# A change to a kernel

A Trainium2 kernel in raw Bass. Each change is traced through the code before it is run; then its result is given, and at the end why.

## The inputs

From the reference program:

~~~python
D_MODEL = 1024
BATCH = 1
SEQ = 512
DEPTH = 1
D_MIX = D_MODEL
ATTN_HEAD_DIM = 64
ATTN_HEADS = (D_MIX // 2) // ATTN_HEAD_DIM
ATTN_KV_HEADS = 2
ATTN_WIDTH = ATTN_HEADS * ATTN_HEAD_DIM
ATTN_KV_WIDTH = ATTN_KV_HEADS * ATTN_HEAD_DIM
WINDOW = 128
BLOCK = 128
ROPE_THETA = 10000.0
GLA_HEADS = 4
GLA_WIDTH = D_MIX - ATTN_WIDTH
GLA_DV = GLA_WIDTH // GLA_HEADS
GLA_DK = GLA_DV // 2
GLA_QK_WIDTH = GLA_HEADS * GLA_DK
GLA_GATE_RANK = 16
GLA_GATE_TAU = 16.0
GLA_CHUNK = 64
D_FF = 2816
PLE_DIM = 256
EPS = 1e-6
IN_SIZES = (ATTN_WIDTH, ATTN_KV_WIDTH, ATTN_KV_WIDTH,
            GLA_QK_WIDTH, GLA_QK_WIDTH, GLA_WIDTH, GLA_GATE_RANK, GLA_WIDTH)
D_IN = sum(IN_SIZES)
DEPTH_2 = 2
MEM_LEN = 256
BLOCK_Q = 128
CONV_W = 3
CONV_CH = D_MODEL // 2
DIFF_HEADS = 4
DIFF_HEAD_DIM = 64
DIFF_V_DIM = 2 * DIFF_HEAD_DIM
DIFF_QK = DIFF_HEADS * 2 * DIFF_HEAD_DIM
DIFF_WIDTH = DIFF_HEADS * DIFF_V_DIM
EVEN_IN = 3 * CONV_CH + 2 * DIFF_QK + DIFF_WIDTH
SB_HEADS = 16
def setup_inputs(seed=0):
    out = dict(first_inputs(seed))
    for name, value in second_inputs(seed + 1).items():
        if name != "x":
            out[name + "_2"] = value
    return out
def setup_inputs(seed=0):
    import zlib
    import numpy as np
    out = dict(_drawn_inputs(seed))
    spreads = {}
    factors = {'q_norm': 8.0,
     'k_norm': 7.386,
     'attn_sinks': 8.0,
     'ple_gate_norm': 4.704,
     'norm_xattn_2': 8.0,
     'norm_mem_2': 8.0,
     'norm_ffn_2': 3.997,
     'even_q_gain_2': 7.149,
     'even_k_gain_2': 7.4,
     'even_subln_2': 6.174,
     'x_q_gain_2': 8.0,
     'x_k_gain_2': 8.0}
    for name, (base, spread) in spreads.items():
        noise = np.random.default_rng([zlib.crc32(name.encode()), seed]).standard_normal(out[name].shape)
        drawn = base * np.exp(spread * noise) if base else spread * noise
        out[name] = __import__('jax').numpy.asarray(drawn.astype(out[name].dtype))
    for name, factor in factors.items():
        out[name] = (out[name] * factor).astype(out[name].dtype)
    return out
~~~

## The kernel

This version passes the check below. Parts that the changes do not touch are left out, as marked.

~~~python
from contextlib import ExitStack
import concourse.bass as bass
import numpy as np
from concourse import mybir
P = 128
SEQ = 512
D = 1024
KT = D // P
DFF = 2816
FT = DFF // P
EPS = 1e-6
NEG = -1e30
TILES = 16
SLAB = TILES * P
NB = SEQ // P
MEM = 256
# ... lines 17 to 23 left out
MLP_SLABS = sum(GROUPS) + DOWN * len(GROUPS)
MIX1_SLABS = 10
MIX1_FIRST = 6
# ... lines 27 to 31 left out
AT_MIX1 = AT_MLP1 + MLP_SLABS
# ... lines 33 to 45 left out
M1C = 2 * SEQ + P + 2 * P
LAM0 = 0.8 - 0.6
SLIDE_ITEMS = [(t, b) for t in range(4) for b in range(NB)]
DIFF_ITEMS = [(h, b) for h in range(4) for b in range(NB)]
CROSS_ITEMS = [(h, half) for h in range(4) for half in range(2)]
# ... lines 51 to 55 left out
CROSS_BESIDE = [("keys", 1), ("values", 1), ("keys", 2), ("keys", 3), ("half", 2), ("half", 2), ("half", 3), ("half", 3)]
CROSS_SUMS = {1: (1, False), 3: (2, True), 4: (3, False)}
CROSS_ENDS = {0: 6, 1: 7, 2: 8, 3: 9, 5: 10, 7: 11}
# ... lines 59 to 66 stand in the diff
    at, ends, i = {}, {}, 0
    for c, n in enumerate(steps):
        for q in range(4):
            at.setdefault(i + q * n // 4, []).append(4 * c + q)
        i += n
        ends[i - 1] = c
    return at, ends
def cut_at(t, kb):
# ... lines 75 to 81 stand in the diff
    for name, n in sizes:
        out[name] = at
# ... lines 84 to 94 left out
    def done(self, sem):
        k = sem.name
        self.n[k] = self.n.get(k, 0) + 1
        self.eng.wait_ge(sem, self.i * self.per.get(k, 0) + self.n[k])
# ... lines 99 to 106 left out
def build(nc, wstream, gains, conv_w, lam_in, base, rope, later, gla_masks, alibi, gate_up,
          x_in, p_in, mem_in, out):
    ctx = ExitStack()
    with ctx:
        def sb(name, shape, dt=FP32, scope=ctx):
            return scope.enter_context(nc.sbuf_tensor(name, shape, dt))
        def sem(name):
            return ctx.enter_context(nc.semaphore(name))
# ... lines 115 to 126 left out
        ident, ones, halves = cbase[:, 0, :], cbase[:, 1, :], cbase[:, 2, :]
        g_sb = sb("g_sb", [P, GAINS])
        stat = sb("stat", [P, 32])
        sq = sb("sq", [P, 2, SEQ])
        rs = sb("rs", [P, 2, SEQ])
# ... lines 132 to 137 left out
        tmp = sb("tmp", [P, SEQ])
        def gcol(name, k=0, n=1):
            return g_sb[:, GAIN[name] + k:GAIN[name] + k + n]
# ... lines 141 to 150 left out
        with ExitStack() as s:
            m1_gq = sb("m1_gq", [P, 2, SEQ], FP32, s)
            m1_gk = sb("m1_gk", [P, 2, SEQ], FP32, s)
# ... lines 154 to 179 stand in the diff
            rs_emb = sb("rs_emb", [P, SEQ], FP32, s)
        with ExitStack() as s:
# ... lines 182 to 184 left out
            ev_v = sb("ev_v", [P, NB, SEQ], FP32, s)
# ... lines 186 to 207 left out
        ps = ctx.enter_context(nc.psum_tensor("ps", [P, 8, SEQ], FP32))
# ... lines 209 to 217 left out
        acc_free = sem("acc_free")
# ... lines 219 to 223 left out
        op_ready = sem("op_ready")
# ... lines 225 to 233 left out
        tile_ready = sem("tile_ready")
# ... lines 235 to 239 left out
        v_step = sem("v_step")
# ... lines 241 to 250 left out
        slide_copied = sem("slide_copied")
# ... lines 252 to 254 left out
        z_ready = sem("z_ready")
        soft_ready = sem("soft_ready")
# ... lines 257 to 266 stand in the diff
        gl_s_ready = sem("gl_s_ready")
        gl_o_ready = sem("gl_o_ready")
# ... lines 269 to 285 left out
        aux = {k: sem("landed_" + k) for k in
               ["m1_c", "gup", "gl_mask", "p", "bias", "lam", "mem0", "mem1", "taps0", "taps1", "od_mask"]}
        out_written = sem("out_written")
# ... lines 289 to 296 stand in the diff
        def acc(c, j):
            return ps[:, pair_of(c) + j, :]
# ... lines 299 to 301 left out
        def scores_of(it, j, w):
            return ps[:, 4 + 2 * (it % 2) + j, 0:w]
# ... lines 304 to 309 stand in the diff
            return ap.unsqueeze(1).to_broadcast([ap.shape[0], n, ap.shape[1]])
        block = ctx.enter_context(nc.Block())
# ... lines 312 to 361 left out
        def _(pe):
# ... lines 363 to 444 left out
            def mlp(at):
                def up(c, off=0, wait=None, pieces=False):
                    to_features(c, off, wait=wait, pieces=pieces)
                def down(c, size, off, h):
                    for d in range(DOWN):
                        if c + d == SLABS - 1:
                            by_halves(c + d, size)
                        else:
                            to_features(c + d, off, h_hi, h_lo, size, wait=(h_ready, h) if d == 0 else None)
                up(at, wait=(op_ready, n["op"]), pieces=(at == 0))
# ... lines 455 to 467 left out
            def project(at, heads=0):
                for d in range(DOWN):
                    to_features(at + d, wait=(op_ready, n["op"]) if d == 0 else None, last=(d == DOWN - 1),
                                meanwhile=heads if d == 0 else 0)
                n["op"] += KT
            def quarter_features(c, q):
                if q == 0:
                    start_slab(c)
                j = q // 2
                for k in range(KT // 2 * (q % 2), KT // 2 * (q % 2 + 1)):
                    w = slice((j * KT + k) * P, (j * KT + k + 1) * P)
                    mm_(acc(c, j), w_hi[:, c % 4, w], op_hi[:, k, :], start=(k == 0), stop=False)
                    mm_(acc(c, j), w_hi[:, c % 4, w], op_lo[:, k, :], start=False, stop=False)
                    mm = mm_(acc(c, j), w_lo[:, c % 4, w], op_hi[:, k, :], start=False, stop=(k == KT - 1))
                if q == 3:
                    mm.then_inc(slab_done, 1)
# ... lines 484 to 490 stand in the diff
                for k in range(KT):
                    xh, xl = op_hi[:, k, r * P:(r + 1) * P], op_lo[:, k, r * P:(r + 1) * P]
# ... lines 493 to 497 left out
            def attention(slabs, items, score_parts, p_blocks, outputs, turn_banks, between):
                i0, N, T = n["it"], len(items), len(turn_banks)
                pe.wait_ge(rs_used, n["job"])
                pe.wait_ge(acc_free, slabs + 2)
                for i in range(N + 2):
                    if i < N:
                        if i >= 2:
                            pe.wait_ge(e_ready, i0 + i - 1)
                        parts = score_parts(i, *items[i])
# ... lines 507 to 531 left out
            to_features(c, wait=(op_ready, n["op"]))
# ... lines 533 to 538 left out
            pe.wait_ge(aux["m1_c"], 16)
# ... lines 540 to 559 left out
            def slide_scores(i, t, b):
                lo = max(b - 1, 0) * P
                w = (b + 1) * P - lo
                return [(ps[:, 4 + 2 * (i % 2) + j, 0:w], m1_q[64 * j:64 * j + 64, t, b * P:(b + 1) * P],
# ... lines 564 to 570 stand in the diff
                w = 2 if b else 1
                if b == 0 and t >= 1:
                    pe.wait_ge(slide_copied, t)
# ... lines 574 to 583 left out
            attention(AT_MIX1 + MIX1_FIRST, SLIDE_ITEMS, slide_scores, slide_blocks, slide_out, [2],
                      slide_between)
            pe.wait_ge(slide_copied, 4)
            pe.wait_ge(e_ready, n["it"])
            def gl_products(l):
                q, k = (m1_gq, m1_gk) if l == 0 else (gl_q, gl_k)
# ... lines 590 to 597 stand in the diff
                                o = (2 * b + t) * P
                                at = slice((2 * bp + b) * P, (2 * bp + b + 1) * P)
# ... lines 600 to 647 stand in the diff
            start_slab(c)
            pe.wait_ge(p_cut, 2)
            for o in range(KT):
                if o >= 2:
                    pe.wait_ge(tile_ready, TILES_PLE + o - 1)
# ... lines 653 to 659 left out
            to_features(AT_PLE + 1, wait=(op_ready, n["op"]))
# ... lines 661 to 665 left out
            for d in range(4):
                to_features(c + d, wait=(op_ready, n["op"]) if d == 0 else None)
# ... lines 668 to 696 left out
            def cross(at, layer):
# ... lines 698 to 700 left out
                def project_keys(h):
# ... lines 702 to 707 left out
                    for k in range(KT):
                        if h == 0:
                            pe.wait_ge(mem_ready, KT * layer + k + 1)
                        for j in range(2):
                            o, w = ps[:, keys, j * MEM:(j + 1) * MEM], slice((j * KT + k) * P, (j * KT + k + 1) * P)
                            mm_(o, w_hi[:, c % 4, w], cr_mhi[:, k, :], start=(k == 0 and j == 0), stop=False,
                                skip_group_check=True)
                            mm_(o, w_hi[:, c % 4, w], cr_mlo[:, k, :], start=False, stop=False,
                                skip_group_check=True)
                            mm = mm_(o, w_lo[:, c % 4, w], cr_mhi[:, k, :], start=False, stop=(k == KT - 1),
                                     skip_group_check=True)
# ... lines 719 to 862 left out
        def _(act):
            done = Signals(act).done
            n = {"sq": 0, "job": 0, "tile": 0, "it": 0, "h": 0, "conv": 0, "summed": 0, "xsq": 0, "norm": 0,
                 "used": 0}
            f_ = nc.scalar.activation
            def high(c, off=0, half=0):
                if c >= SLABS:
                    return
                act.wait_ge(w_landed[c % 2], 16 * half + 16 * (c // 2))
                if c >= 4:
                    act.wait_ge(slab_done, off + (c - 3))
                elif c == 3:
                    act.wait_ge(slab_done, off + 1)
                f_(w_hi[:, c % 4, :], w_raw[:, c % 2, :], ACT.Copy).then_inc(w_hi_ready, 1)
            def logs_and_exps():
                nc.scalar.preload_act_table_set("natural_log_exp_and_others")
            def load(name, dst, src):
                act.dma_start(dst, src).then_inc(aux[name], 16)
            def square(src):
                if n["sq"] >= 2:
                    act.wait_ge(sq_summed, n["sq"] - 1)
                f_(sq[:, n["sq"] % 2, 0:src.shape[1]], src, ACT.Square).then_inc(sq_ready, 1)
                n["sq"] += 1
            def square_made(src, slab=None):
                if slab is not None:
                    act.wait_ge(acc_free, slab + 3)
                else:
                    n["tile"] += 1
                    act.wait_ge(tile_ready, n["tile"])
                square(src)
# ... lines 893 to 942 left out
            def inverse_rms_x(row=rs_x, columns=rs_col[:, 0:NB]):
# ... lines 944 to 951 left out
                for dst, _ in pairs:
                    ins = f_(dst, dst, ACT.Exp, scale=-0.5)
                ins.then_inc(rs_x_ready, 1)
            def mlp(at, conv=False):
# ... lines 956 to 958 left out
                def finish_up(c, f, i):
# ... lines 960 to 969 left out
                    else:
                        act.wait_ge(scaled_ready, 8 * i + (n["h"] + f + 1))
                        f_(sil[:, c % 2, :], sil[:, c % 2, :], ACT.Silu).then_inc(sil_ready, 1)
# ... lines 973 to 989 left out
            def exponentials(it, s, width, sinks=None):
                act.wait_ge(m_ready, it + 1)
                st = 16 * (it % 2)
                for j in range(2):
                    o = s[:, it % 2, j, 0:width]
                    ins = f_(o, scores_of(it, j, width), ACT.Exp, bias=stat[:, st + 2 + j:st + 3 + j], scale=0.125,
                             accum_out=stat[:, st + 4 + j:st + 5 + j])
                    if sinks is not None:
                        ins = f_(stat[:, st + 6 + j:st + 7 + j], gcol("sinks", sinks + j), ACT.Exp,
                                 bias=stat[:, st + 2 + j:st + 3 + j])
                ins.then_inc(e_ready, 1)
            def copy_turned(it, pt, width, banks):
                act.wait_ge(pt_ready, it + 1)
                if it - n["it"] >= 2:
# ... lines 1004 to 1016 stand in the diff
            def high_piece(c, q):
                act.wait_ge(piece_landed[c][q], 16)
                f_(piece_of_slab(w_hi[:, c, :], q), piece_of_slab(w_raw[:, c, :], q), ACT.Copy
                   ).then_inc(piece_hi_ready if q < PIECES - 1 else w_hi_ready, 1)
            logs_and_exps()
            for q in range(PIECES):
# ... lines 1023 to 1026 left out
                for k in range(2 * q, 2 * q + 2):
                    f_(op_hi[:, k, :], x[:, k, :], ACT.Copy, scale=gcol("ffn1", k)).then_inc(op_hi_ready, 1)
# ... lines 1029 to 1034 left out
            f_(ident_r[:], ident, ACT.Copy).then_inc(ident_ready, 1)
# ... lines 1036 to 1043 left out
            act.wait_ge(aux["m1_c"], 16)
            f_(m1_band[:], m1_c[:, 2 * SEQ + P:M1C], ACT.Copy).then_inc(band_ready, 1)
# ... lines 1046 to 1061 left out
            f_(sp, m1_la[:].rearrange("p a n -> p (a n)"), ACT.Abs).then_inc(a_step, 1)
            done(a_step)
            f_(sp, sp, ACT.Exp, scale=-1.0).then_inc(a_step, 1)
            done(a_step)
            f_(sp, sp, ACT.Ln, bias=1.0).then_inc(soft_ready, 1)
# ... lines 1067 to 1095 stand in the diff
            norm_x("ffn2", AT_MLP2, False)
            load("p", pl_p[:].rearrange("p a n -> p (a n)"), p_in)
            mlp(AT_MLP2)
            norm_x("ple_gate", AT_PLE, True)
            high(AT_PLE + 3)
            for k in range(KT):
                if k < KT - 1:
                    n["tile"] += 1
                    act.wait_ge(tile_ready, n["tile"])
# ... lines 1105 to 1110 left out
            def gate(d):
                for j in range(2):
                    act.wait_ge(gate_scaled, 2 * d + j + 1)
                    f_(pl_g[:, j, :], pl_g[:, j, :], ACT.Sigmoid).then_inc(gated, 1)
# ... lines 1115 to 1124 left out
            act.wait_ge(aux["bias"], 16)
            for h in range(4):
                ins = f_(ev_bias[:, h, :], ev_s[:, h // 2, h % 2, :], ACT.Copy)
            ins.then_inc(bias_ready, 1)
# ... lines 1129 to 1244 left out
        def _(dve):
# ... lines 1246 to 1255 left out
            def operand(k, src):
                cut(src, op_hi[:, k, :], op_lo[:, k, :], op_ready)
                n["op"] += 1
            def apply(dst, src, gain, cols=SEQ, last=True):
                dve.wait_ge(rs_ready, n["job"] + 1)
                ins = v.scalar_tensor_tensor(dst, src, gain, rs[:, n["job"] % 2, 0:cols], ALU.mult, ALU.mult)
                if last:
                    ins.then_inc(rs_used, 1)
                    done(rs_used)
                    n["job"] += 1
                else:
                    ins.then_inc(v_step, 1)
                    done(v_step)
# ... lines 1269 to 1322 left out
            def keep(c, dsts, scale=None):
                dve.wait_ge(slab_done, c + 1)
                for j, dst in enumerate(dsts):
                    rows = dst.shape[0]
                    if scale is None:
                        ins = v.tensor_tensor(dst, acc(c, j)[0:rows, :], rs_x[0:rows, :], ALU.mult)
                    else:
                        ins = v.scalar_tensor_tensor(dst, acc(c, j), scale, rs_x[:], ALU.mult, ALU.mult)
                    if j == len(dsts) - 1:
                        ins.then_inc(acc_free, 1)
                        done(acc_free)
                    else:
                        ins.then_inc(v_step, 1)
                        done(v_step)
            def keep_rows(c, dst, cols=256):
                dve.wait_ge(slab_done, c + 1)
                v.tensor_tensor(dst, acc_rows(c)[:, :, 0:cols], rs_rows(NB, cols), ALU.mult).then_inc(acc_free, 1)
                done(acc_free)
# ... lines 1341 to 1424 left out
            def maxima(it, width, sinks=None):
                dve.wait_ge(s_ready, it + 1)
                st = 16 * (it % 2)
                mx, negm = stat[:, st:st + 2], stat[:, st + 2:st + 4]
                v.tensor_reduce(mx, ps[:, 4 + 2 * (it % 2):6 + 2 * (it % 2), 0:width], AX, ALU.max).then_inc(v_step, 1)
                done(v_step)
                if sinks is None:
                    v.tensor_scalar(negm, mx, -0.125, None, ALU.mult).then_inc(m_ready, 1)
                else:
                    v.scalar_tensor_tensor(negm, mx, -0.125, neg_sinks[:, sinks:sinks + 2], ALU.mult, ALU.min
                                           ).then_inc(m_ready, 1)
                done(m_ready)
            def probabilities(it, s, width, sinks=False, lam=None):
                dve.wait_ge(e_ready, it + 1)
                st = 16 * (it % 2)
                total, r = stat[:, st + 4:st + 6], stat[:, st + 8:st + 10]
                if sinks:
                    v.tensor_tensor(total, total, stat[:, st + 6:st + 8], ALU.add).then_inc(v_step, 1)
                    done(v_step)
                v.reciprocal(r, total).then_inc(v_step, 1)
                done(v_step)
                a, b = s[:, it % 2, 0, 0:width], s[:, it % 2, 1, 0:width]
                if lam is None:
                    v.tensor_scalar(a, a, r[:, 0:1], None, ALU.mult).then_inc(v_step, 1)
                    done(v_step)
                    v.tensor_scalar(b, b, r[:, 1:2], None, ALU.mult).then_inc(p_ready, 1)
                    done(p_ready)
                else:
                    v.tensor_scalar(r[:, 1:2], r[:, 1:2], lam, None, ALU.mult).then_inc(v_step, 1)
                    done(v_step)
                    v.tensor_scalar(a, a, r[:, 0:1], None, ALU.mult).then_inc(v_step, 1)
# ... lines 1456 to 1462 stand in the diff
                        maxs(i0 + i, i)
                    if 1 <= i <= N:
                        probs(i0 + i - 1, i - 1)
                    if i >= 3:
# ... lines 1467 to 1472 stand in the diff
            v.memset(stat[:, 31:32], 0.0).then_inc(acc_free, 1)
            done(acc_free)
# ... lines 1475 to 1495 left out
            def rotated(tile):
                dve.wait_ge(rot_ready, n["rot"] + 1)
                v.tensor_tensor(tmp[:], ps[:, 5 + n["rot"] % 2, :], sin, ALU.mult).then_inc(rot_read, 1)
# ... lines 1499 to 1503 left out
                v.tensor_tensor(tile, tile, tmp[:], ALU.add).then_inc(v_step, 1)
# ... lines 1505 to 1516 left out
            v.tensor_tensor(m1_v[:], acc_rows(c + 3)[:, :, 0:P], rs_rows(NB, P), ALU.mult).then_inc(v_step, 1)
# ... lines 1518 to 1527 left out
            for t in range(2):
                v.tensor_scalar(m1_la[:, t, :], ps[:, 6 + t, :], gcol("gate_b", t), None,
                                ALU.add).then_inc(z_ready, 1)
# ... lines 1531 to 1535 left out
            v.scalar_tensor_tensor(la, la, 0.0, sq[:].rearrange("p a n -> p (a n)"),
                                   ALU.min, ALU.subtract).then_inc(v_step, 1)
# ... lines 1538 to 1540 left out
            for t in range(2):
                for b in range(NB):
                    at = slice(b * P, (b + 1) * P)
                    v.tensor_tensor_scan(m1_b[:, t, at], ones, m1_la[:, t, at], 0.0, ALU.mult, ALU.add).then_inc(v_step, 1)
                    done(v_step)
# ... lines 1546 to 1652 stand in the diff
            update_and_norm(AT_MIX1 + MIX1_SLABS, "ffn2")
            dve.wait_ge(aux["p"], 16)
# ... lines 1655 to 1671 left out
            def gate(d):
# ... lines 1673 to 1682 left out
                for j in range(2):
                    k = 2 * d + j
                    dve.wait_ge(gated, k + 1)
                    v.tensor_tensor(tmp[:], pl_g[:, j, :], pl_e[:, k, :], ALU.mult).then_inc(v_step, 1)
                    done(v_step)
                    ins = v.tensor_tensor(x[:, k, :], x[:, k, :], tmp[:], ALU.add)
# ... lines 1689 to 1912 left out
def _features(w):
    t = _tiles(w, [w[:, i:i + P] for i in range(0, w.shape[1], P)])
    if len(t) % 2:
        t.append(np.zeros_like(t[0]))
    return [_pair(t[i], t[i + 1]) for i in range(0, len(t), 2)]
def _positions(w):
    pad = -w.shape[1] % 256
    if pad:
        w = np.concatenate([w, np.zeros((w.shape[0], pad), w.dtype)], axis=1)
    return [w[:, i:i + 256].reshape(KT, P, 256).transpose(1, 0, 2).reshape(P, SLAB)
            for i in range(0, w.shape[1], 256)]
# ... lines 1924 to 1927 left out
    for size in GROUPS:
# ... lines 1929 to 1935 left out
def _shape_constants():
# ... lines 1937 to 1941 left out
    turn = np.zeros((P, P), f)
    for m in range(P):
        turn[m + 32 if m % 64 < 32 else m - 32, m] = -1.0 if m % 64 < 32 else 1.0
    q, k = np.arange(P)[:, None], np.arange(2 * P)[None, :]
    rel = k - P - q
# ... lines 1947 to 1957 stand in the diff
    return base, rope, later, gla, alibi
def lay_out(i):
    w_in = i["w_in"][0]
    aq, ak, av, gq, gk, gv, glr, gog = np.split(w_in, np.cumsum([512, 128, 128, 256, 256, 512, 16])[:7], axis=1)
    order = [h for t in range(4) for h in (t, t + 4)]
    aq = aq.reshape(D, 8, 64)[:, order].reshape(D, 512)
    w_out = i["w_out"][0]
    w_out = np.concatenate([w_out[:512].reshape(8, 64, D)[order].reshape(512, D), w_out[512:]])
# ... lines 1966 to 1972 stand in the diff
    slabs += [np.concatenate([t.reshape(P, 2 * P) for t in pt], axis=1)]
    slabs += _features(i["ple_w_gate"][0])
    ew = i["even_w_in_2"][0]
    slabs += _features(ew[:, 1536:2560]) + _positions(ew[:, 2560:3072])
# ... lines 1977 to 1996 left out
    bp = _by_partition
    twice = lambda v: np.concatenate([v, v])
    cols = {
# ... lines 2000 to 2017 left out
    base, rope, later, gla, alibi = _shape_constants()
# ... lines 2019 to 2041 left out
~~~

## The check

Each version is built for the chip and then run in the instruction-level simulator with its race detector on. The run must end, and the outputs must be finite and agree with the reference within bounds. A version can fail by a data race, a semaphore race, a deadlock, NaN or inf, wrong values, a read of memory that it has not written, or a refusal by the build. The simulator fills memory that was never written with NaN and refuses most reads of bytes that still belong to an earlier tile.

## Change 1, to the kernel above

~~~diff
--- before.py
+++ after.py
@@ -59,8 +59,7 @@
 PAIRS = KT
 SOFTPLUS_LINEAR = 30.0
 Z_BANKS = [4, 6, 0]
-OP_SLIDE = 2 * KT
-TILES_PLE = 4
+TILES_PLE = 0
 TILES_DIFF = TILES_PLE + KT - 1
 LEVELS = 7
 def spread_quarters(steps):
@@ -75,7 +74,9 @@
     return [9 * P, 6 * P, 2 * P * (1 + t % 2), P * (t % 2)][kb]
 def weight_at(t, kb):
     return [7 * P, 4 * P, 2 * P, P * (t % 2)][kb]
-SLIDE_QUARTERS, SLIDE_ENDS = spread_quarters([4, 4, 4, 4])
+SLIDE_QUARTERS, SLIDE_ENDS = spread_quarters([8, 8])
+SLIDE_QUARTERS[16], SLIDE_QUARTERS[17] = [8], [9]
+MASKED = 6
 DIFF_QUARTERS, DIFF_ENDS = spread_quarters([3, 2, 3, 2, 3, 2])
 def column_map(sizes):
     at, out = 0, {}
@@ -154,26 +155,24 @@
             m1_gv = sb("m1_gv", [P, NB, SEQ], FP32, s)
             m1_gog = sb("m1_gog", [P, 4, SEQ], FP32, s)
             m1_b = sb("m1_b", [P, 2, SEQ], FP32, s)
+            m1_q = sb("m1_q", [P, 4, SEQ], FP32, s)
+            m1_la = sb("m1_la", [P, 2, SEQ], FP32, s)
+            gl_end = sb("gl_end", [P, 2, NB], FP32, s)
             with ExitStack() as t:
-                m1_q = sb("m1_q", [P, 4, SEQ], FP32, t)
+                m1_glr = sb("m1_glr", [16, SEQ], FP32, t)
+                m1_gup = sb("m1_gup", [16, 2, P], FP32, t)
                 m1_k = sb("m1_k", [P, SEQ], FP32, t)
                 m1_v = sb("m1_v", [P, NB, P], FP32, t)
-                m1_la = sb("m1_la", [P, 2, SEQ], FP32, t)
-                m1_c = sb("m1_c", [P, M1C], FP32, t)
                 m1_band = sb("m1_band", [P, 2 * P], FP32R, t)
                 m1_s = sb("m1_s", [P, 2, 2, 2 * P], FP32, t)
                 m1_pt = sb("m1_pt", [P, 2, 4 * P], FP32, t)
-                m1_glr = sb("m1_glr", [16, SEQ], FP32, t)
-                m1_gup = sb("m1_gup", [16, 2, P], FP32, t)
+                m1_c = sb("m1_c", [P, M1C], FP32, t)
             with ExitStack() as t:
-                gl_kn = sb("gl_kn", [P, 2, NB, P], FP32, t)
-                gl_state = sb("gl_state", [P, NB, 2, P], FP32, t)
-                gl_e = sb("gl_e", [P, 2 * SEQ], FP32, t)
+                gl_mask = sb("gl_mask", [P, (MASKED - 1) * P // 4], FP32, t)
+                gl_state = sb("gl_state", [P, NB - 1, 2, P], FP32, t)
                 gl_q = sb("gl_q", [P, 2, SEQ], FP32, t)
                 gl_k = sb("gl_k", [P, 2, SEQ], FP32, t)
-                gl_mask = sb("gl_mask", [P, LEVELS + 1, P], FP32, t)
                 gl_a = sb("gl_a", [P, 2, 8, P], FP32, t)
-                gl_end = sb("gl_end", [P, 2, NB], FP32, t)
         with ExitStack() as s:
             pl_e = sb("pl_e", [P, KT, SEQ], FP32, s)
             pl_g = sb("pl_g", [P, 2, SEQ], FP32, s)
@@ -257,10 +256,11 @@
         silu_ready = sem("silu_ready")
         gl_e_ready = sem("gl_e_ready")
         gl_x_ready = sem("gl_x_ready")
+        gl_kend_ready = sem("gl_kend_ready")
+        gl_c_ready = sem("gl_c_ready")
         gl_qk_ready = sem("gl_qk_ready")
         gl_p_ready = sem("gl_p_ready")
         gl_a_ready = sem("gl_a_ready")
-        gl_pv_done = sem("gl_pv_done")
         gl_kt_ready = sem("gl_kt_ready")
         gl_kn_ready = sem("gl_kn_ready")
         gl_u_ready = sem("gl_u_ready")
@@ -289,8 +289,10 @@
         SS = 4
         JOB_BANKS = [4, 7]
         def pair_of(c):
-            if AT_MIX1 + MIX1_FIRST <= c < AT_MIX1 + MIX1_SLABS:
+            if AT_MIX1 + MIX1_FIRST <= c < AT_MIX1 + MIX1_FIRST + 2:
                 return 0
+            if c == AT_MIX1 + MIX1_SLABS:
+                return 5
             if AT_EVEN + EVEN_FIRST <= c < AT_EVEN + EVEN_SLABS:
                 return 2
             return 2 * (c % 2)
@@ -304,6 +306,13 @@
         def piece_of_slab(tile, q):
             n = KT // PIECES * P
             return tile.rearrange("p (j q n) -> p j q n", j=2, q=PIECES, n=n)[:, :, q, :]
+        def level_mask(l):
+            m = gl_mask[:].bitcast(mybir.dt.uint8)
+            return m[:, (l - 1) * P:l * P]
+        def gl_raw(bp):
+            return ps[:, 4 + 2 * bp:6 + 2 * bp, :].rearrange("p c (a n) -> p (c a) n", n=P)
+        def k_to_end():
+            return m1_c[:, 0:2 * SEQ].rearrange("p (t n) -> p t n", t=2)
         def keys_bank(at):
             return 2 * (at % 2)
         def spread(ap, n):
@@ -484,7 +493,7 @@
             def quarter_positions(c, r):
                 if r == 0:
                     start_slab(c)
-                cols = P if c == AT_MIX1 + MIX1_SLABS - 1 else 2 * P
+                cols = P if c == AT_MIX1 + MIX1_FIRST + 1 else 2 * P
                 wh = w_hi[:, c % 4, :].rearrange("p (k n) -> p k n", k=KT)[:, :, 0:cols]
                 wl = w_lo[:, c % 4, :].rearrange("p (k n) -> p k n", k=KT)[:, :, 0:cols]
                 o = acc_rows(c)[:, r, 0:cols]
@@ -564,7 +573,7 @@
                          m1_k[64 * j:64 * j + 64, lo:(b + 1) * P], m1_band[:, 2 * P - w:2 * P]) for j in range(2)]
             def slide_between(i):
                 for q in SLIDE_QUARTERS.get(i, []):
-                    (quarter_features if q < 8 else quarter_positions)(AT_MIX1 + MIX1_FIRST + q // 4, q % 4)
+                    (quarter_positions if q < 8 else quarter_features)(AT_MIX1 + MIX1_FIRST + q // 4, q % 4)
             def slide_blocks(it, t, b):
                 return [m1_s[:, it % 2, j, a * P:(a + 1) * P] for j in range(2) for a in range(2 if b else 1)]
             def slide_out(it, t, b):
@@ -590,8 +599,12 @@
                 if l > 0:
                     pe.wait_ge(gl_qk_ready, l)
                 for bp in range(2):
-                    if l > 0:
+                    if 0 < l <= MASKED:
                         pe.wait_ge(gl_a_ready, 2 * (l - 1) + bp + 1)
+                    elif l > MASKED:
+                        pe.wait_ge(gl_c_ready, 2 * (l - 1 - MASKED) + bp + 1)
+                    elif bp:
+                        pe.wait_ge(gl_s_ready, NB - 1)
                     for b in range(2):
                         for t in range(2):
                             for j in range(2):
@@ -600,48 +613,47 @@
                                 mm = mm_(ps[:, 4 + 2 * bp + j, o:o + P], k[64 * j:64 * j + 64, t, at],
                                          q[64 * j:64 * j + 64, t, at], start=True, stop=True)
                     mm.then_inc(gl_p_ready, 1)
-            def gl_values(l):
-                for bp in range(2):
-                    pe.wait_ge(gl_a_ready, 2 * l + bp + 1)
-                    for j in range(2):
-                        for b in range(2):
-                            for t in range(2):
-                                h, blk = 2 * t + j, 2 * bp + b
-                                mm = mm_(ps[:, h, blk * P:(blk + 1) * P], m1_gv[:, blk, h * P:(h + 1) * P],
-                                         gl_a[:, bp, 4 * j + 2 * b + t, :], start=(l == 0 and blk == 0),
-                                         stop=(l == LEVELS and blk == 0), skip_group_check=True)
-                    mm.then_inc(gl_pv_done, 1)
-            gl_products(0)
-            gl_values(0)
-            gl_products(1)
-            for l in range(1, LEVELS + 1):
-                if l < LEVELS:
-                    gl_products(l + 1)
-                gl_values(l)
-            pe.wait_ge(gl_qk_ready, LEVELS + 1)
+            def gl_fill(q):
+                quarter_features(AT_MIX1 + MIX1_FIRST + q // 4, q % 4)
+            pe.wait_ge(gl_kend_ready, 1)
             for t in range(2):
                 for b in range(NB - 1):
-                    mm = nc.tensor.transpose(ps[:, 4 + t, b * P:(b + 1) * P], gl_k[:, t, b * P:(b + 1) * P], ident)
+                    mm = nc.tensor.transpose(ps[:, 4 + t, b * P:(b + 1) * P], k_to_end()[:, t, b * P:(b + 1) * P], ident)
             mm.then_inc(gl_kt_ready, 1)
+            gl_fill(10)
             pe.wait_ge(gl_kn_ready, 2)
             for b in range(NB - 1):
                 for t in range(2):
                     for j in range(2):
                         h = 2 * t + j
                         mm = mm_(ps[64 * j:64 * j + 64, 6 + t, b * P:(b + 1) * P],
-                                 gl_kn[:, t, b, 64 * j:64 * j + 64], m1_gv[:, b, h * P:(h + 1) * P],
+                                 sq[:, t, b * P + 64 * j:b * P + 64 * j + 64], m1_gv[:, b, h * P:(h + 1) * P],
                                  start=True, stop=True)
             mm.then_inc(gl_u_ready, 1)
+            gl_fill(11)
+            gl_products(0)
+            for l in range(1, LEVELS + 1):
+                gl_products(l)
+                if l <= 4:
+                    gl_fill(11 + l)
+            pe.wait_ge(acc_free, AT_MIX1 + MIX1_SLABS + 2)
             for b in range(1, NB):
-                pe.wait_ge(gl_s_ready, b)
                 for t in range(2):
                     for j in range(2):
                         h = 2 * t + j
-                        mm = mm_(ps[:, h, b * P:(b + 1) * P], gl_state[64 * j:64 * j + 64, b, t, :],
-                                 gl_q[64 * j:64 * j + 64, t, b * P:(b + 1) * P], start=False,
-                                 stop=(b == NB - 1), skip_group_check=True)
+                        mm_(ps[:, h, b * P:(b + 1) * P], gl_state[64 * j:64 * j + 64, b - 1, t, :],
+                            rs[64 * j:64 * j + 64, t, b * P:(b + 1) * P], start=(b == 1), stop=False,
+                            skip_group_check=True)
+            for bp in range(2):
+                pe.wait_ge(gl_c_ready, 2 * (LEVELS - MASKED) + bp + 1)
+                for j in range(2):
+                    for b in range(2):
+                        for t in range(2):
+                            h, blk = 2 * t + j, 2 * bp + b
+                            mm = mm_(ps[:, h, blk * P:(blk + 1) * P], m1_gv[:, blk, h * P:(h + 1) * P],
+                                     gl_a[:, bp, 4 * j + 2 * b + t, :], start=False, stop=(blk == NB - 1),
+                                     skip_group_check=True)
             mm.then_inc(gl_o_ready, 1)
-            pe.wait_ge(tile_ready, 4)
             project(AT_MIX1 + MIX1_SLABS, 4)
             mlp(AT_MLP2)
             c = AT_PLE
@@ -1004,13 +1016,15 @@
                     act.wait_ge(pv_ready, it - 1)
                 f_(pt[:, it % 2, 0:width], ps[:, banks[it % len(banks)], 0:width], ACT.Copy
                    ).then_inc(pt_copied, 1)
-            def attention(N, exps, copies, c, between):
+            def attention(N, exps, copies, c, between, beside={}):
                 i0 = n["it"]
                 for i in range(N + 1):
                     if i < N:
                         exps(i0 + i, i)
                     if i - 1 in between:
                         high(c + between[i - 1] + 3)
+                    if i in beside:
+                        beside[i]()
                     if i >= 1:
                         copies(i0 + i - 1, i - 1)
                 n["it"] += N
@@ -1067,29 +1081,53 @@
             def slide_exps(it, i):
                 t, b = SLIDE_ITEMS[i]
                 exponentials(it, m1_s, 2 * P if b else P, sinks=2 * t)
+            def to_start():
+                f_(m1_la[:], m1_b[:], ACT.Exp)
+                f_(gl_end[:], m1_b[:].rearrange("p t (b n) -> p t b n", n=P)[:, :, :, P - 1], ACT.Exp
+                   ).then_inc(gl_x_ready, 1)
+            def to_end():
+                act.wait_ge(gl_e_ready, 1)
+                for t in range(2):
+                    for b in range(NB):
+                        at = slice(b * P, (b + 1) * P)
+                        ins = f_(m1_la[:, t, at], m1_b[:, t, at], ACT.Exp, scale=-1.0,
+                                 bias=m1_b[:, t, (b + 1) * P - 1:(b + 1) * P])
+                ins.then_inc(gl_x_ready, 1)
+            def level_exp(l):
+                act.wait_ge(gl_e_ready, l + 1)
+                f_(m1_la[:], m1_la[:], ACT.Exp).then_inc(gl_x_ready, 1)
+            load("gl_mask", gl_mask[:], gla_masks)
             attention(len(SLIDE_ITEMS), slide_exps,
                       lambda it, i: copy_turned(it, m1_pt, 4 * P if SLIDE_ITEMS[i][1] else 2 * P, [2]),
-                      c + MIX1_FIRST, SLIDE_ENDS)
-            act.wait_ge(acc_free, AT_MIX1 + 7 + 3)
+                      c + MIX1_FIRST, SLIDE_ENDS, {4: to_start, 8: to_end, 12: lambda: level_exp(1)})
+            act.wait_ge(gl_kt_ready, 1)
+            for t in range(2):
+                f_(sq[:, t, 0:(NB - 1) * P], ps[:, 4 + t, 0:(NB - 1) * P], ACT.Copy).then_inc(gl_kn_ready, 1)
+            def gl_cornered(l):
+                half = 1 << (l - 1)
+                for bp in range(2):
+                    act.wait_ge(gl_p_ready, 2 * l + bp + 1)
+                    if l == MASKED:
+                        act.wait_ge(gl_a_ready, 2 * (MASKED - 1) + bp + 1)
+                    for j in range(0, P, 2 * half):
+                        ins = f_(gl_a[j:j + half, bp, :, j + half:j + 2 * half],
+                                 gl_raw(bp)[j:j + half, :, j + half:j + 2 * half], ACT.Copy)
+                    ins.then_inc(gl_c_ready, 1)
+            for l in range(2, LEVELS + 1):
+                level_exp(l)
+                if l == 3:
+                    high(AT_MIX1 + MIX1_FIRST + 2 + 3)
+            gl_cornered(MASKED)
+            high(AT_MIX1 + MIX1_FIRST + 3 + 3)
+            act.wait_ge(acc_free, AT_MIX1 + MIX1_SLABS + 2)
             f_(m1_gog[:], m1_gog[:], ACT.Silu).then_inc(silu_ready, 1)
             logs_and_exps()
-            act.wait_ge(slide_copied, 4)
-            load("gl_mask", gl_mask[:].rearrange("p a b -> p (a b)"), gla_masks)
-            for l in range(LEVELS + 2):
-                act.wait_ge(gl_e_ready, l + 1)
-                f_(gl_e[:], gl_e[:], ACT.Exp).then_inc(gl_x_ready, 1)
-            act.wait_ge(gl_e_ready, LEVELS + 3)
-            f_(gl_end[:], gl_end[:], ACT.Exp).then_inc(gl_x_ready, 1)
-            act.wait_ge(gl_kt_ready, 1)
-            act.wait_ge(op_ready, OP_SLIDE + 4)
-            for t in range(2):
-                f_(gl_kn[:, t, 0:NB - 1, :], ps[:, 4 + t, 0:(NB - 1) * P].rearrange("p (b n) -> p b n", n=P),
-                   ACT.Copy).then_inc(gl_kn_ready, 1)
-            square_gl = lambda h: square_made(gl_a[:].rearrange("p a b n -> p (a b n)")[:, h * SEQ:(h + 1) * SEQ])
-            square_gl(0)
+            gl_cornered(LEVELS)
+            act.wait_ge(gl_o_ready, 1)
+            square(ps[:, 0, :])
             for h in range(4):
                 if h < 3:
-                    square_gl(h + 1)
+                    square(ps[:, h + 1, :])
                 inverse_rms(P)
             for d in range(DOWN - 1):
                 high(AT_MIX1 + MIX1_SLABS + d + 3)
@@ -1456,7 +1494,7 @@
                     done(v_step)
                     v.scalar_tensor_tensor(a, b, r[:, 1:2], a, ALU.mult, ALU.add).then_inc(p_ready, 1)
                     done(p_ready)
-            def attention(N, maxs, probs, outs, between, ends):
+            def attention(N, maxs, probs, outs, between, ends, beside={}):
                 i0 = n["it"]
                 for i in range(N + 3):
                     if i < N:
@@ -1467,6 +1505,8 @@
                         outs(i0 + i - 3, i - 3)
                     if i in ends:
                         between(ends[i])
+                    if i in beside:
+                        beside[i]()
                 n["it"] += N
             v.memset(stat[:, 30:31], 0.0).then_inc(acc_free, 1)
             done(acc_free)
@@ -1546,107 +1586,97 @@
             v.tensor_scalar(neg_sinks[:], gcol("sinks", 0, 8), -1.0, None, ALU.mult).then_inc(v_step, 1)
             done(v_step)
             def slide_between(k):
-                if k < 2:
-                    keep(c + 6 + k, [m1_gog[:, 2 * k, :], m1_gog[:, 2 * k + 1, :]])
-                elif k == 2:
-                    keep_rows(c + 8, m1_gv[:, :, P:3 * P])
-                elif k == 3:
-                    keep_rows(c + 9, m1_gv[:, :, 3 * P:4 * P], cols=P)
+                if k == 0:
+                    keep_rows(c + 6, m1_gv[:, :, P:3 * P])
+                else:
+                    keep_rows(c + 7, m1_gv[:, :, 3 * P:4 * P], cols=P)
             def slide_out(it, i):
                 t, b = SLIDE_ITEMS[i]
                 if b == NB - 1:
                     dve.wait_ge(pv_ready, it + 1)
                     v.tensor_copy(m1_q[:, t, :], ps[:, 3, :]).then_inc(slide_copied, 1)
                     done(slide_copied)
-            attention(len(SLIDE_ITEMS),
-                      lambda it, i: maxima(it, 2 * P if SLIDE_ITEMS[i][1] else P, 2 * SLIDE_ITEMS[i][0]),
-                      lambda it, i: probabilities(it, m1_s, 2 * P if SLIDE_ITEMS[i][1] else P, sinks=True),
-                      slide_out, slide_between, SLIDE_ENDS)
             b_flat = m1_b[:].rearrange("p a n -> p (a n)")
-            def gl_mul(dst, src):
-                return v.tensor_tensor(dst[:].rearrange("p a n -> p (a n)"), src[:].rearrange("p a n -> p (a n)"),
-                                       gl_e[:], ALU.mult)
-            def gl_masked(l):
-                for bp in range(2):
-                    dve.wait_ge(gl_p_ready, 2 * l + bp + 1)
-                    if l >= 1:
-                        dve.wait_ge(gl_pv_done, 2 * (l - 1) + bp + 1)
-                    raw = ps[:, 4 + 2 * bp:6 + 2 * bp, :].rearrange("p c (a n) -> p (c a) n", n=P)
-                    v.tensor_tensor(gl_a[:, bp, :, :], raw, spread(gl_mask[:, l, :], 8),
-                                    ALU.mult).then_inc(gl_a_ready, 1)
-                    done(gl_a_ready)
+            e_flat = m1_la[:].rearrange("p a n -> p (a n)")
+            def from_start():
+                dve.wait_ge(gl_x_ready, 1)
+                v.tensor_tensor(rs[:], m1_gq[:], m1_la[:], ALU.mult).then_inc(gl_e_ready, 1)
+                done(gl_e_ready)
             def gl_decays(l):
                 half, size = 1 << (l - 1), 1 << l
                 bb = b_flat.rearrange("p (a n) -> p a n", n=size)
-                ee = gl_e[:].rearrange("p (a n) -> p a n", n=size)
+                ee = e_flat.rearrange("p (a n) -> p a n", n=size)
                 mid = bb[:, :, half - 1:half].to_broadcast([P, 2 * SEQ // size, half])
                 v.tensor_tensor(ee[:, :, 0:half], mid, bb[:, :, 0:half], ALU.subtract).then_inc(v_step, 1)
                 done(v_step)
                 v.tensor_tensor(ee[:, :, half:size], bb[:, :, half:size], mid, ALU.subtract).then_inc(gl_e_ready, 1)
                 done(gl_e_ready)
-                if l == 1:
-                    gl_masked(0)
-                elif l - 2 < 4:
-                    operand(l - 2, m1_q[:, l - 2, :])
-                dve.wait_ge(gl_x_ready, l)
-                dve.wait_ge(gl_p_ready, 2 * l)
+            def from_end():
+                dve.wait_ge(gl_x_ready, 2)
+                v.tensor_tensor(k_to_end(), m1_gk[:], m1_la[:], ALU.mult).then_inc(gl_kend_ready, 1)
+                done(gl_kend_ready)
+                gl_decays(1)
+            attention(len(SLIDE_ITEMS),
+                      lambda it, i: maxima(it, 2 * P if SLIDE_ITEMS[i][1] else P, 2 * SLIDE_ITEMS[i][0]),
+                      lambda it, i: probabilities(it, m1_s, 2 * P if SLIDE_ITEMS[i][1] else P, sinks=True),
+                      slide_out, slide_between, SLIDE_ENDS, {6: from_start, 10: from_end})
+            def gl_scaled(l):
+                half, size = 1 << (l - 1), 1 << l
                 parts = lambda t: t[:].rearrange("p a n -> p (a n)").rearrange("p (a n) -> p a n", n=size)
                 a, b = (0, size) if l == 1 else (half, half)
-                v.tensor_tensor(parts(gl_q)[:, :, a:size], parts(m1_gq)[:, :, a:size], ee[:, :, a:size],
+                dve.wait_ge(gl_x_ready, l + 2)
+                if l > 1:
+                    dve.wait_ge(gl_p_ready, 2 * l)
+                v.tensor_tensor(parts(gl_q)[:, :, a:size], parts(m1_gq)[:, :, a:size], parts(m1_la)[:, :, a:size],
                                 ALU.mult).then_inc(v_step, 1)
                 done(v_step)
-                v.tensor_tensor(parts(gl_k)[:, :, 0:b], parts(m1_gk)[:, :, 0:b], ee[:, :, 0:b],
+                v.tensor_tensor(parts(gl_k)[:, :, 0:b], parts(m1_gk)[:, :, 0:b], parts(m1_la)[:, :, 0:b],
                                 ALU.mult).then_inc(gl_qk_ready, 1)
                 done(gl_qk_ready)
+            def gl_masked(l):
+                for bp in range(2):
+                    dve.wait_ge(gl_p_ready, 2 * l + bp + 1)
+                    if l == 0:
+                        ins = v.tensor_tensor(gl_a[:, bp, :, :], gl_raw(bp), spread(ident, 8), ALU.mult)
+                    else:
+                        ins = v.copy_predicated(gl_a[:, bp, :, :], spread(level_mask(l), 8), gl_raw(bp))
+                    ins.then_inc(gl_a_ready, 1)
+                    done(gl_a_ready)
+            def gl_states():
+                dve.wait_ge(gl_u_ready, 1)
+                v.tensor_copy(gl_state[:, 0, :, :], ps[:, 6:8, 0:P]).then_inc(gl_s_ready, 1)
+                done(gl_s_ready)
+                for b in range(2, NB):
+                    for t in range(2):
+                        ins = v.scalar_tensor_tensor(gl_state[:, b - 1, t, :], gl_state[:, b - 2, t, :],
+                                                     gl_end[:, t, b - 1:b], ps[:, 6 + t, (b - 1) * P:b * P],
+                                                     ALU.mult, ALU.add)
+                        if t:
+                            ins.then_inc(gl_s_ready, 1)
+                            done(gl_s_ready)
+                        else:
+                            ins.then_inc(v_step, 1)
+                            done(v_step)
+            gl_scaled(1)
+            gl_decays(2)
+            gl_states()
             dve.wait_ge(aux["gl_mask"], 16)
-            for l in range(1, LEVELS + 1):
-                gl_decays(l)
-                if l > 1:
-                    gl_masked(l - 1)
-            dve.wait_ge(gl_p_ready, 2 * (LEVELS + 1))
-            blocks = b_flat.rearrange("p (a n) -> p a n", n=P)
-            ends = blocks[:, :, P - 1:P]
-            v.tensor_copy(gl_e[:], b_flat).then_inc(gl_e_ready, 1)
-            done(gl_e_ready)
-            gl_masked(LEVELS)
-            dve.wait_ge(gl_x_ready, LEVELS + 1)
-            gl_mul(gl_q, m1_gq).then_inc(v_step, 1)
-            done(v_step)
-            v.tensor_tensor(gl_e[:].rearrange("p (a n) -> p a n", n=P), ends.to_broadcast([P, 2 * NB, P]),
-                            blocks, ALU.subtract).then_inc(gl_e_ready, 1)
-            done(gl_e_ready)
-            dve.wait_ge(gl_x_ready, LEVELS + 2)
-            gl_mul(gl_k, m1_gk).then_inc(gl_qk_ready, 1)
-            done(gl_qk_ready)
-            v.tensor_copy(gl_end[:].rearrange("p a b -> p (a b)").unsqueeze(2), ends).then_inc(gl_e_ready, 1)
-            done(gl_e_ready)
-            dve.wait_ge(gl_x_ready, LEVELS + 3)
-            dve.wait_ge(gl_u_ready, 1)
-            v.tensor_copy(gl_state[:, 1, :, :], ps[:, 6:8, 0:P]).then_inc(gl_s_ready, 1)
-            done(gl_s_ready)
-            for b in range(2, NB):
-                dve.wait_ge(gl_s_ready, b - 1)
-                for t in range(2):
-                    ins = v.scalar_tensor_tensor(gl_state[:, b, t, :], gl_state[:, b - 1, t, :],
-                                                 gl_end[:, t, b - 1:b], ps[:, 6 + t, (b - 1) * P:b * P],
-                                                 ALU.mult, ALU.add)
-                    if t:
-                        ins.then_inc(gl_s_ready, 1)
-                        done(gl_s_ready)
-                    else:
-                        ins.then_inc(v_step, 1)
-                        done(v_step)
+            gl_masked(0)
+            for l in range(2, LEVELS + 1):
+                if l > 2:
+                    gl_decays(l)
+                gl_masked(l - 1) if l - 1 < MASKED else None
+                if l == 3:
+                    keep(c + 8, [m1_gog[:, 0, :], m1_gog[:, 1, :]])
+                elif l == 6:
+                    keep(c + 9, [m1_gog[:, 2, :], m1_gog[:, 3, :]])
+                gl_scaled(l)
+            for t in range(4):
+                operand(t, m1_q[:, t, :])
+            dve.wait_ge(silu_ready, 1)
             dve.wait_ge(gl_o_ready, 1)
-            dve.wait_ge(gl_pv_done, 2 * (LEVELS + 1))
-            gl_o = gl_a[:].rearrange("p a b n -> p (a b n)")
             for h in range(4):
-                v.tensor_copy(gl_o[:, h * SEQ:(h + 1) * SEQ], ps[:, h, :]).then_inc(tile_ready, 1)
-                done(tile_ready)
-                n["tile"] += 1
-            dve.wait_ge(silu_ready, 1)
-            for h in range(4):
-                dve.wait_ge(tile_ready, h + 1)
-                apply(tmp[:], gl_o[:, h * SEQ:(h + 1) * SEQ], gcol("gla_out"))
+                apply(tmp[:], ps[:, h, :], gcol("gla_out"))
                 v.tensor_tensor(tmp[:], tmp[:], m1_gog[:, h, :], ALU.mult).then_inc(v_step, 1)
                 done(v_step)
                 operand(4 + h, tmp[:])
@@ -1947,11 +1977,11 @@
     band = np.where((rel <= 0) & (rel > -P), 0.0, NEG)
     rope = np.concatenate([np.cos(ang), np.sin(ang), turn, band], axis=1).astype(f)
     later = np.concatenate([-1.0 * (i >= j), -np.ones((P, P)), np.where(j > i, 0.0, NEG)], axis=1).astype(f)
-    gla = [i == j]
-    for l in range(1, LEVELS + 1):
+    gla = []
+    for l in range(1, MASKED):
         size, half = 1 << l, 1 << (l - 1)
         gla.append((i // size == j // size) & (i % size < half) & (j % size >= half))
-    gla = np.concatenate(gla, axis=1).astype(f)
+    gla = np.concatenate(gla, axis=1).astype(np.uint8).view(f)
     dist = np.arange(P)[:, None] + (NB - 1) * P - np.arange(SEQ)[None, :]
     slopes = 2.0 ** (-8.0 * np.arange(1, 5) / 4)
     alibi = np.concatenate([np.where(dist >= 0, -8 * s * dist, NEG) for s in slopes], axis=1).astype(f)
@@ -1966,7 +1996,7 @@
     kg = _tiles(w_in, [ak, glr])
     slabs = _mlp(i["ffn1_w_gate"][0], i["ffn1_w_up"][0], i["ffn1_w_down"][0])
     slabs += _features(aq) + [_pair(kg[0], kg[1])] + _positions(np.concatenate([av, gv[:, :P]], axis=1))
-    slabs += _features(gq) + _features(gk) + _features(gog) + _positions(gv[:, P:]) + _features(w_out)
+    slabs += _features(gq) + _features(gk) + _positions(gv[:, P:]) + _features(gog) + _features(w_out)
     slabs += _mlp(i["ffn2_w_gate"][0], i["ffn2_w_up"][0], i["ffn2_w_down"][0])
     proj = i["ple_w_proj"][0]
     pt = _tiles(proj, [proj[:, k:k + P] for k in range(0, D, P)])
~~~

### Trace

1. The hunks, in order.
 - Constants: `TILES_PLE` goes 4 to 0 and `OP_SLIDE` goes. Slide quarters become `[8, 8]` with entries 16 and 17 added, and `MASKED = 6`.
 - SBUF: `m1_q`, `m1_la`, `gl_end` move to the outer scope, `gl_e` and `gl_kn` go, `gl_mask` shrinks, `m1_c` stands last.
 - Semaphores: `gl_kend_ready` and `gl_c_ready` come, `gl_pv_done` goes.
 - `pair_of`: slabs +6, +7 on banks 0-1, +10 on banks 5-6, +8 and +9 by parity.
 - Helpers `level_mask`, `gl_raw`, `k_to_end`.
 - PE: positions before features, `gl_fill`, states before values, one value pass into banks 0-3.
 - ACT: `beside` work, corner copies, `square(ps[...])`.
 - DVE: decays written in `m1_la`, `copy_predicated`, `apply` straight from PSUM.
 - Host: uint8 masks, slab order.

2. Slide quarters. `spread_quarters([8, 8])` gives i = 0,2,4,6 for quarters 0-3 and 8,10,12,14 for 4-7, with ends at 7 and 15. Quarters 8 and 9 run at i = 16, 17, and PE's loop `range(N + 2)` reaches 17. `gl_fill(10)`, `gl_fill(11)` finish slab +8; fills 12-15 make slab +9. The host order `_features(gk) + _positions(gv[:, P:]) + _features(gog)` gives +6, +7 positions and +8, +9 features. The 128-column slab is +7, matching `cols = P if c == AT_MIX1 + MIX1_FIRST + 1`.

3. Banks of the fills. MLP has sum(GROUPS) = 22 plus a multiple of `DOWN`, so with AT_MLP1 even AT_MIX1 is even: slab +8 takes banks 0-1, +9 takes 2-3. Does +9 hit the slide output in bank 3? `pe.wait_ge(slide_copied, 4)` stands before it. Slab +8 follows +7 in the same pair. `start_slab` is left out, so its exact wait is not visible. If it compares pairs, it needs +7 kept (DVE i = 15), fed by PE i = 14, with no cycle.

4. Could slab +9 deadlock? Fill 12 follows `gl_products(1)`, while `keep(c + 8, ...)` comes after `gl_masked(2)`, which needs products 2. A wait for +8 to be kept would be a cycle; a wait for +7 would not. The pair differs from +8's, so a pair-derived rule needs only +7. The deciding line is unseen; no printed line makes the cycle.

5. Overlay bytes. First inner scope: glr 0-2048, gup -3072, k -5120, v -7168, band -8192, s -12288, pt -16384, c -22016. Second: mask 0-640, state -3712, gl_q -7808, gl_k -11904, gl_a -20096. The mask DMA overwrites glr, whose matmuls precede the softplus that ACT already ran. Does `gl_a` half 1 (16000-20096) destroy `k_to_end` (16384-20480)? It is written after `gl_p_ready` 2, which PE issues after the transposes. `gl_q`/`gl_k` cover k, v, band and s; DVE's last `slide_out` waited `pv_ready` 16, after every PE read. `k_to_end` replaces cos and sin, read only by DVE's earlier rotations. Outer plus first inner scope is 12320 + 22016 = 34336 against 34304, a growth of 32 bytes.

6. Decay handshake. `to_start` at ACT i = 4 has no wait of its own; is `m1_b` written? `exponentials` waited `m_ready` 5, incremented by DVE after the scans, each closed by `done(v_step)`. It sets `gl_x_ready` 1; `from_start` at DVE 6 sets `gl_e_ready` 1; `to_end` at ACT 8 waits 1 and sets x = 2; `from_end` at DVE 10 waits 2 and `gl_decays(1)` sets e = 2; `level_exp(1)` at ACT 12 waits 2, sets 3. Afterwards `level_exp(l)` waits l + 1 and `gl_scaled(l)` waits l + 2; at l = 7 these are 8 and 9, both reached. Each DVE stage depends on an earlier ACT index, so nothing circles. Exponents are differences of a falling sum, hence at most zero.

7. `sq` and `rs` as scratch. ACT writes `sq` after `gl_kt_ready`; softplus already used it, and DVE's read precedes the `m_ready` values ACT waited. PE reads it after `gl_kn_ready` 2. `rs` is written by DVE i = 6, after earlier norms were applied; PE reads it after `gl_kend_ready`. The next ACT writes to both come after `gl_o_ready`.

8. Banks 4-7. Transposes fill 4-5, states 6-7. Products 0 for bp = 1 overwrites 6-7 after `gl_s_ready` 3: one copy plus two updates gives exactly 3. Products l = 1..6 wait `gl_a_ready` 1..12; l = 7 waits `gl_c_ready` 1, 2. `gl_masked` runs for 0..5, twelve increments. `gl_cornered(6)` waits `gl_p_ready` 13, 14 and `gl_a_ready` 11, 12; level 7 waits 15, 16. `gl_q`/`gl_k` rewriting at l waits `gl_p_ready` 2l, so level l-1 was read.

9. Operands. `copy_predicated` takes an SBUF uint8 mask, 640 bytes as 160 floats, and one PSUM data input, within the PSUM page's limit of one tensor input from PSUM for VectorE. Corners start at partitions 0 or 64 with 32 or 64 rows. Level 6, half 32, gives rows 0-31, columns 32-63, the same condition as the old mask. Stale halves of `gl_q` fall outside the mask.

10. Values pass. `start=(b == 1)` clears each bank h once; blocks 2, 3 and later 0 find clear bits and overwrite, then the value matmuls add on blocks 1-3. This is the Trainium skill's PSUM page rule for a write without the first flag. `acc_free` +12 means +9 was kept, so banks 0-3 are free. `gl_c_ready` 3, 4 and the earlier `gl_a_ready` 12 cover `gl_a`. Block 0 has no state term, correctly.

11. Output norm. ACT squares bank h+1 before finishing job h, so it can read bank h+2 while DVE applies bank h: different banks. Sums use banks 4 and 7, slab +10 banks 5-6, and `gl_c_ready` 4 has freed them. Slab +11 (banks 2-3) follows +10, which needs all eight operands, hence all applies. Do the four `operand(t, m1_q...)` writes race PE reading `op_hi` for +9? `keep(c + 9)` waited its `slab_done` first.

12. Counts downstream. Removed `tile_ready` increments were four; `TILES_PLE = 0` and ACT's direct `square` drop the matching waits. ACT's `high` calls run +9, +10, +11, +12 and then +13, the old sequence. `high(c+12)` waits slab +8, already done at that point. Values of `m1_gv` are covered by `slide_copied` 4, which follows both keeps.

13. Forecast. No printed line yields a fault. The riskiest access is the reuse of `m1_c` and `sq`/`rs`, closed by `gl_kend_ready`, `gl_kt_ready` and `gl_o_ready`. The remaining doubt is the unseen `start_slab` wait and the early-load placement of `m1_c`. A pass is expected.

Verdict before the run: it passes the check (chance of passing: 77 in 100).

### Result

The version passed the check. It also gave the right result on a Trainium2 chip.

## Why change 1 passed

A near version failed with a data race:

~~~text
RaceCondition: Single-core race (core 0)
WRITE(gl_q) without proper synchronization with prior op READ(m1_c) which is PE instruction #2332, but this WRITE is only synchronized with PE instructions through #2330.
Prior Instruction I-2286 :  PE Matmult out=[dt.float32@ps_set+2176:[[4096, 128], [1, 128]]] in=[dt.float32@cbase_set:[[384, 128], [1, 128]], dt.float32@m1_c_set+128:[[1408, 128], [1, 128]]] start_tensor_calc=True stop_tensor_calc=True is_transpose=True tile_size=(128, 128) tile_position=(0, 0) 
[cut]
~~~

From that version to this one:

~~~diff
--- before.py
+++ after.py
@@ -162,5 +162,4 @@
                 m1_glr = sb("m1_glr", [16, SEQ], FP32, t)
                 m1_gup = sb("m1_gup", [16, 2, P], FP32, t)
-                m1_c = sb("m1_c", [P, M1C], FP32, t)
                 m1_k = sb("m1_k", [P, SEQ], FP32, t)
                 m1_v = sb("m1_v", [P, NB, P], FP32, t)
@@ -168,4 +167,5 @@
                 m1_s = sb("m1_s", [P, 2, 2, 2 * P], FP32, t)
                 m1_pt = sb("m1_pt", [P, 2, 4 * P], FP32, t)
+                m1_c = sb("m1_c", [P, M1C], FP32, t)
             with ExitStack() as t:
                 gl_mask = sb("gl_mask", [P, (MASKED - 1) * P // 4], FP32, t)
~~~

The weak spot is DVE's first write into the second overlay, `gl_scaled(1)`. It waits only `gl_x_ready` 3, which ACT reaches at slide item 12. Nothing there tells DVE that PE has finished transposing `k_to_end()`, which lies in `m1_c`.

The passing version avoids this by placement. With `m1_c` declared last, it occupies bytes 16384-22016 of the inner scope, clear of `gl_q` at 3712-7808. Only `gl_a` lies over `k_to_end()`, in its bp = 1 half at 16000-20096. `gl_masked(0)` writes that half after `dve.wait_ge(gl_p_ready, 2 * l + bp + 1)`, value 2. PE gives that value in `gl_products(0)`, after the transposes, and the Trainium skill's PSUM page says matmuls complete in program order.

In the near version `m1_c` followed `m1_gup`, at 3072-8704, so `k_to_end()` was 3072-7168, under `gl_q`. The message names the pair: WRITE(gl_q) against a transpose reading `m1_c_set+128`. That is t = 0, b = 1, bytes 3584-4096, the first block that `gl_q` overlaps. The deciding rule, from the code and the message, is that bytes which one engine overwrites after another has read them need a wait covering that other engine's last read.

The trace in hindsight. The forecast was right. Step 5 decided it: its byte map and "written after `gl_p_ready` 2" close the risk that the near version exposes.

Step 13 is false where it says the `m1_c` reuse is "closed by `gl_kend_ready`, `gl_kt_ready` and `gl_o_ready`". `gl_kend_ready` orders the write before PE's read, only ACT waits on `gl_kt_ready`, and `gl_o_ready` comes after the overwrite. `gl_p_ready` 2 closes it, as step 5 had it.

Step 3's parity of AT_MIX1 and step 4's `start_slab` wait rest on left-out lines. The pass settles the deadlock doubt of step 4 and step 13's doubt about placing `m1_c`. Step 5 mislabels one figure: its 12320 is not the outer scope but only `m1_q`, `m1_la` and `gl_end`, the tiles moved into it; the whole outer scope is 40992 bytes, so the totals are 63008 against 62976. The growth of 32 bytes and the other recounted figures hold.

To carry over. When a change gives a buffer in overlaid scopes a new late reader, map both scopes in bytes and check that the first write of each overlapping tile comes behind a wait that covers that reader, such as one on an increment carried by the reader itself or by a later compute instruction of its engine; declaration order alone can decide it.
